# A change to a kernel

A Trainium2 kernel in Tile. Each change is traced through the code before it is run; then its result is given, and at the end why.

## The inputs

From the reference program:

~~~python
D_MODEL = 1024
BATCH = 1
SEQ = 2048
DEPTH = 2
N_MEM = 256
N_MIXERS = 2
N_A = (DEPTH + 1) // 2
N_B = DEPTH // 2
MIX_WIDTH = D_MODEL
MEM_HEADS = 4
MEM_HEAD_DIM = MIX_WIDTH // 4 // MEM_HEADS
MEM_WIDTH = MEM_HEADS * MEM_HEAD_DIM
MIXER_WIDTH = MIX_WIDTH - MEM_WIDTH
GLA_HEADS = 4
GLA_DV = MIXER_WIDTH // GLA_HEADS
GLA_DK = GLA_DV // 2
GLA_HK = GLA_HEADS * GLA_DK
GLA_GATE_RANK = 16
GLA_GATE_TAU = 16.0
GLA_CHUNK = 64
GLA_IN = 2 * GLA_HK + MIXER_WIDTH + GLA_GATE_RANK + MEM_WIDTH + MIX_WIDTH
DIL_GROUPS = ((128, 1), (512, 4), (2048, 16))
DIL_HEADS = 6
DIL_HEAD_DIM = MIXER_WIDTH // DIL_HEADS
DIL_IN = len(DIL_GROUPS) * 3 * MIXER_WIDTH + MEM_WIDTH + MIX_WIDTH
ROPE_THETA = 500000.0
ROPE_DIM = DIL_HEAD_DIM // 4
NORM_EPS = 1e-6
kernel_name = "hybrid_gla_dilated_memxattn"
_drawn_inputs = setup_inputs
def setup_inputs(seed: int = 0) -> dict:
    key = jax.random.key(seed)
    ks = jax.random.split(key, 16)
    f32 = jnp.float32
    nrm = lambda k, shape, scale: jax.random.normal(k, shape, f32) * scale
    return {
        "x": nrm(ks[0], (BATCH, SEQ, D_MODEL), 1.0),
        "mem": nrm(ks[1], (BATCH, N_MEM, D_MODEL), 1.0),
        "mem_norm_w": 1.0 + nrm(ks[2], (D_MODEL,), 0.02),
        "norm_w": 1.0 + nrm(ks[3], (DEPTH, D_MODEL), 0.02),
        "w_memkv": nrm(ks[4], (DEPTH, D_MODEL, 2 * MEM_WIDTH), D_MODEL ** -0.5),
        "w_out": nrm(ks[5], (DEPTH, MIX_WIDTH, D_MODEL), MIX_WIDTH ** -0.5),
        "w_in_a": nrm(ks[6], (N_A, D_MODEL, GLA_IN), D_MODEL ** -0.5),
        "w_gate_up": nrm(ks[7], (N_A, GLA_GATE_RANK, GLA_HK), GLA_GATE_RANK ** -0.5),
        "b_gate": nrm(ks[8], (N_A, GLA_HK), 0.1),
        "gla_norm_w": 1.0 + nrm(ks[9], (N_A, GLA_DV), 0.02),
        "w_in_b": nrm(ks[10], (N_B, D_MODEL, DIL_IN), D_MODEL ** -0.5),
        "final_norm_w": 1.0 + nrm(ks[11], (D_MODEL,), 0.02),
    }
def setup_inputs(seed=0):
    import zlib
    import numpy as np
    out = dict(_drawn_inputs(seed))
    spreads = {}
    factors = {'mem_norm_w': 8.0,
     'norm_w': 3.057,
     'b_gate': 2.872,
     'gla_norm_w': 5.984,
     'final_norm_w': 2.829}
    for name, (base, spread) in spreads.items():
        noise = np.random.default_rng([zlib.crc32(name.encode()), seed]).standard_normal(out[name].shape)
        drawn = base * np.exp(spread * noise) if base else spread * noise
        out[name] = __import__('jax').numpy.asarray(drawn.astype(out[name].dtype))
    for name, factor in factors.items():
        out[name] = (out[name] * factor).astype(out[name].dtype)
    return out
~~~

## The kernel

This version passes the check below. Parts that the changes do not touch are left out, as marked.

~~~python
import math
from contextlib import ExitStack
import concourse.bass as bass
import concourse.tile as tile
from concourse import mybir
F32 = mybir.dt.float32
F32R = mybir.dt.float32r
F16 = mybir.dt.float16
BF16 = mybir.dt.bfloat16
I32 = mybir.dt.int32
AF = mybir.ActivationFunctionType
ALU = mybir.AluOpType
AX = mybir.AxisListType
P = 128
T = 2048
D = 1024
KT = 8
NB = 16
# ... lines 19 to 28 left out
MANUAL = ("PE", "DVE", "Activation", "Pool")
SUMS_AT = (6, 8, 10, 12, 13, 14)
SWAP = [(i + 16) % 32 for i in range(32)]
def trunk(ctx, tc, a, out):
    nc = tc.nc
    PE, V, A, G, SY = nc.tensor, nc.vector, nc.scalar, nc.gpsimd, nc.sync
    uid = [0]
    def tl(pool, shape, dt, tag):
        uid[0] += 1
        return pool.tile(shape, dt, name=f"{tag}_{uid[0]}", tag=tag)
    def pool(name, bufs=1, side="left", space=None):
        kw = {"space": space} if space is not None else {"side": side}
        return tc.tile_pool(name=name, bufs=bufs, **kw)
# ... lines 42 to 49 left out
    sp = ctx.enter_context(pool("small", 4))
    stg = ctx.enter_context(pool("stg", 1))
# ... lines 52 to 74 left out
    one1 = col()
    G.memset(one1, 1.0)
    def bcast_row(ap, n):
        return bass.AP(tensor=ap.tensor, offset=ap.offset, ap=[[0, P], [1, n]])
    def pow2(dst_s, dst_inv, src, lo, target):
        e = tl(sp, [P, 1], F32, "p2e")
        V.tensor_scalar(out=e, in0=src, scalar1=lo, scalar2=None, op0=ALU.max)
        V.tensor_scalar(out=e.bitcast(I32), in0=e.bitcast(I32), scalar1=0x7F800000,
                        scalar2=None, op0=ALU.bitwise_and)
        V.tensor_scalar(out=dst_inv, in0=e, scalar1=1.0 / target, scalar2=None, op0=ALU.mult)
# ... lines 85 to 89 left out
    def norm_scale(raw, junk, cps, dve_sq=False):
# ... lines 91 to 99 left out
        V.tensor_tensor(out=rb, in0=rm[:, 0:1], in1=rm[:, 1:2], op=ALU.add)
        tot = bank(cps)[:, 0:1]
        PE.matmul(tot, ones, rb, start=True, stop=True)
        s = tl(sp, [P, 1], F32, "ws")
        A.activation(out=s, in_=tot, func=AF.Ln, bias=tiny)
        A.activation(out=s, in_=s, func=AF.Exp, scale=-0.5, bias=lscale)
        V.tensor_scalar(out=s.bitcast(I32), in0=s.bitcast(I32), scalar1=0x7F800000, scalar2=None,
                        op0=ALU.bitwise_and)
        inv = col()
        V.reciprocal(inv, s)
        return s, inv
    def load_w(wt, srcs, n, invh, staging, tag, cps, dve_sq=False):
        raw = tl(staging, [P, KT, n], F32, tag)
        for c0, ap in srcs:
# ... lines 114 to 117 left out
        s, inv = norm_scale(raw, [wt[:, 1, 4 * i:4 * i + 4, :].bitcast(BF16) for i in range(2)], cps, dve_sq)
        for i in range(2):
            ks = slice(4 * i, 4 * i + 4)
# ... lines 121 to 129 left out
    def rstd_of(ss, n, dim):
        t = tl(sp, [P, n], F32, f"rs{n}")
        A.activation(out=t, in_=ss, func=AF.Ln, scale=1.0 / dim, bias=eps)
        A.activation(out=t, in_=t, func=AF.Exp, scale=-0.5)
        return t
    def rowss(x, junkp):
        j = tl(junkp, [P, D], BF16, "e")
        ss = tl(sp, [P, 1], F32, "ss")
        A.activation(out=j, in_=x, func=AF.Square, accum_out=ss)
# ... lines 139 to 146 left out
    def split_P(src, n, hl, pt):
        fl = hl.rearrange("p a n -> p (a n)")
        hi, lo = fl[:, :n], fl[:, n:2 * n]
        A.activation(out=hi, in_=src, func=AF.Copy)
# ... lines 151 to 154 left out
    def mm3(o, sh, sl, mh, ml, first, last):
        PE.matmul(o, sh, mh, start=first, stop=False)
        PE.matmul(o, sh, ml, start=False, stop=False)
        PE.matmul(o, sl, mh, start=False, stop=last)
# ... lines 159 to 162 left out
    def mem_kv(i, memT, spools):
# ... lines 164 to 169 left out
        for j, w in ((0, wk), (1, wv)):
# ... lines 171 to 178 left out
            tot = colsum(rm)
            s = tl(sp, [P, 1], F32, "ws")
            inv = col()
# ... lines 182 to 188 left out
    def load_mem(i, pl, invs, iq, flip=False):
# ... lines 190 to 199 left out
        V.tensor_scalar(out=sc, in0=iq, scalar1=invs[0], scalar2=0.125 / SQ, op0=ALU.mult, op1=ALU.mult)
        ov = col()
# ... lines 202 to 206 left out
        A.activation(out=q2[:, :, 0, :], in_=tv, func=AF.Copy, scale=SQ)
        V.scalar_tensor_tensor(out=q2[:, :, 1, :], in0=tv, scalar=SQ, in1=q2[:, :, 0, :], op0=ALU.mult,
                               op1=ALU.subtract)
# ... lines 210 to 217 left out
    def mem_scores(mem, qmT, wk, tg, hls):
        kk, kl, vm, sc, nsc, ov = mem
# ... lines 220 to 222 left out
        for hh in range(2):
# ... lines 224 to 237 left out
            hl = tl(hls[hh][0], [P, 2, 512], F16, hls[hh][1]) if isinstance(hls[hh], tuple) else hls[hh]
            ps.append(split_P(p_, 512, hl, p_.bitcast(F16).rearrange("p (a n) -> p a n", n=P)))
        return ps, den
    def mem_pv(mem, sd, om, po):
        kk, kl, vm, sc, nsc, ov = mem
# ... lines 243 to 245 left out
        for hh in range(2):
            pth, ptl = ps[hh]
            for jj in range(2):
                j = hh * 2 + jj
                for m in range(2):
                    ts = slice((jj * 2 + m) * P, (jj * 2 + m + 1) * P)
# ... lines 252 to 257 left out
        V.tensor_scalar(out=den, in0=den, scalar1=ov, scalar2=None, op0=ALU.mult)
        A.activation(out=om, in_=o[:, 256:512], func=AF.Copy)
        V.tensor_tensor(out=om, in0=o[:, 0:256], in1=om, op=ALU.add)
        omv = om.rearrange("p (h d) -> p h d", h=4)
        V.tensor_tensor(out=omv, in0=omv, in1=den.unsqueeze(2).to_broadcast([P, 4, 64]), op=ALU.mult)
    def silu(ps, n, inv, neg, dst, wk, etag="e"):
        e = tl(wk, [P, 512], F32, etag)
        for c0 in range(0, n, 512 if len(inv) == 1 else 256):
            j = c0 // 256
            w = min(n, 512) if len(inv) == 1 else 256
            V.tensor_scalar(out=e[:, c0:c0 + w], in0=ps[:, c0:c0 + w], scalar1=neg[j], scalar2=87.0,
                            op0=ALU.mult, op1=ALU.min)
        A.activation(out=e[:, :n], in_=e[:, :n], func=AF.Exp)
        A.activation(out=e[:, :n], in_=e[:, :n], func=AF.Ln, bias=one1)
        A.activation(out=e[:, :n], in_=e[:, :n], func=AF.Exp, scale=-1.0)
        for c0 in range(0, n, 512 if len(inv) == 1 else 256):
            j = c0 // 256
            w = min(n, 512) if len(inv) == 1 else 256
            V.scalar_tensor_tensor(out=dst[:, c0:c0 + w], in0=ps[:, c0:c0 + w], scalar=inv[j],
                                   in1=e[:, c0:c0 + w], op0=ALU.mult, op1=ALU.mult)
    def neg_of(inv):
        t = col()
        V.tensor_scalar(out=t, in0=inv, scalar1=-1.0, scalar2=None, op0=ALU.mult)
# ... lines 281 to 284 left out
    x1_d = tl(dram, [T, D], F32, "x1d")
# ... lines 286 to 297 left out
    wp = pa_ctx.enter_context(pool("wpa", 5))
# ... lines 299 to 301 left out
    def norm_w_scaled(i, p_, apply=True):
# ... lines 303 to 305 left out
        V.tensor_reduce(out=m, in_=nwb, axis=AX.X, op=ALU.max, apply_absolute_value=True)
        s = tl(sp, [P, 1], F32, "ws")
        inv = col()
# ... lines 309 to 313 left out
        V.tensor_scalar(out=nwb, in0=nwb, scalar1=s, scalar2=None, op0=ALU.mult)
        return nwb, inv
    with ExitStack() as c1:
# ... lines 317 to 321 left out
        def load_x(b):
            xt = tl(k1, [P, D], F32, "x")
            SY.dma_start(xt, x[b * P:(b + 1) * P, :])
            return xt
        def lw1(c0, n, spool, tag="stg"):
# ... lines 327 to 330 left out
        def ga(b):
            xt = xts.pop(b)
# ... lines 333 to 337 left out
            def emit(k0, k1_, t):
                hi = hT[:, 0, k0:k1_, :].rearrange("p k n -> p (k n)")
# ... lines 340 to 366 left out
        V.tensor_reduce(out=bmix, in_=gnw, axis=AX.X, op=ALU.max, apply_absolute_value=True)
        wgu = tl(k0, [96, 384], F32R, "wgu")
        A.activation(out=wgu, in_=wraw, func=AF.Copy)
        V.tensor_tensor(out=wgu[64:96, :], in0=wraw[64:96, :], in1=wgu[64:96, :].bitcast(F32),
                        op=ALU.subtract)
# ... lines 372 to 395 left out
        def pre_a(b, hT):
# ... lines 397 to 429 left out
            br = bank(ps_g)
# ... lines 431 to 487 left out
        def gla2(b, r, aq, S):
# ... lines 489 to 504 left out
            ss = tl(sp, [P, 4], F32, "ss4")
            oj = tl(k2, [P, DV], BF16, "oj")
            for h in range(HA):
                A.activation(out=oj, in_=ob[h // 2][:, (h % 2) * DV:(h % 2 + 1) * DV], func=AF.Square,
                             accum_out=ss[:, h:h + 1])
# ... lines 510 to 526 left out
        for b in range(NB):
# ... lines 528 to 554 left out
            if 2 <= b < 7:
                c0 = 1552 if b == 2 else 1808 + (b - 3) * 256
                w2.append(load_w256(w_in_a[:, c0:c0 + 256], invh0, wp, stg if b % 2 else sga))
    ch = ctx.enter_context(ExitStack())
    h2p = ch.enter_context(pool("h2p", 1, "right"))
    h2T = tl(h2p, [P, 2, KT, T], F16, "h2T")
    with ExitStack() as c2:
# ... lines 562 to 568 left out
        V.tensor_scalar(out=bmix, in0=bmix, scalar1=14.0, scalar2=None, op0=ALU.mult)
        bv = tl(sp, [P, 1], F32, "rm")
        V.tensor_scalar(out=bv, in0=kvi[0][1], scalar1=2.0 ** 14, scalar2=None, op0=ALU.mult)
        V.tensor_tensor(out=bmix, in0=bv, in1=bmix, op=ALU.max)
# ... lines 573 to 582 left out
        def a2_gate(hT):
            sg = tl(k1, [P, D], F32, "sg")
# ... lines 585 to 594 left out
            it = tl(sp, [P, 1], F32, "itok")
            pow2(st, it, gm, 2.0 ** -40, 2.0 ** 14)
            return sg, st, it
        def a2_branch(b, om, sg, st):
# ... lines 599 to 605 left out
            def emit(k0, k1_, t):
                hi = bT[:, 0, k0:k1_, :].rearrange("p k n -> p (k n)")
# ... lines 608 to 612 left out
        def a2_out(b, bT, it):
            cj = tl(sp, [P, 4], F32, "cj")
            V.tensor_scalar(out=cj, in0=iwo, scalar1=it, scalar2=None, op0=ALU.mult)
            xt = tl(k1, [P, D], F32, "x")
# ... lines 617 to 627 left out
        def a2_h2(b, xt):
# ... lines 629 to 631 left out
            if 0 < b < NB - 2:
                hl = as_[:, 2:4].rearrange("p a b n -> p (a b n)")
# ... lines 634 to 638 left out
            def emit(k0, k1_, t):
                tv = t.rearrange("p (k n) -> p k n", n=P)
                hi = h2T[:, 0, k0:k1_, b * P:(b + 1) * P]
# ... lines 642 to 686 left out
        gt = a2_gate(hT)
        xt = None
        for b in range(NB):
            bT = a2_branch(b, om, gt[0], gt[1])
            it = gt[2]
            if b + 1 < NB:
                hT, om = a2_q(b + 1)
                gt = a2_gate(hT)
# ... lines 695 to 699 left out
            xt = xo
# ... lines 701 to 703 left out
    def mm_bank():
        turn[0] += 1
        return bank(ps_x if turn[0] % 3 == 0 else ps_mm)
# ... lines 707 to 717 left out
    wp = c3.enter_context(pool("wpb", 6))
# ... lines 719 to 721 left out
    def pair_raw(c0s, now=True):
# ... lines 723 to 731 left out
    def pair_sq(d):
        d["w"] = [tl(wp, [P, 2, KT, P], F16, "w") for _ in range(d["m"])]
        d["rm"] = tl(sp, [P, 2], F32, "rm")
        for j in range(d["m"]):
            A.activation(out=d["w"][j][:, 1].bitcast(BF16), in_=d["raw"][:, :, j * P:(j + 1) * P], func=AF.Square,
                         accum_out=d["rm"][:, j:j + 1])
    def pair_sum(d, cps, common=False):
# ... lines 739 to 744 left out
        tot = bank(cps)[:, 0:n]
        PE.matmul(tot, ones, rb, start=True, stop=True)
        d["sc"] = tl(sp, [P, n], F32, f"ws{n}")
        A.activation(out=d["sc"], in_=tot, func=AF.Ln, bias=tiny)
        A.activation(out=d["sc"], in_=d["sc"], func=AF.Exp, scale=-0.5, bias=lscale)
    def pair_scale(d):
        n, m, s = d["n"], d["m"], d["sc"]
        V.tensor_scalar(out=s.bitcast(I32), in0=s.bitcast(I32), scalar1=0x7F800000, scalar2=None,
                        op0=ALU.bitwise_and)
        inv = col(n)
        V.reciprocal(inv, s)
        V.tensor_scalar(out=inv, in0=inv, scalar1=invh1, scalar2=None, op0=ALU.mult)
# ... lines 757 to 763 left out
        A.activation(out=d["w"][j][:, 0], in_=d["raw"][:, :, j * P:(j + 1) * P], func=AF.Copy, scale=d["s"][j])
    def pair_lo(d, j):
        w = d["w"][j]
        V.scalar_tensor_tensor(out=w[:, 1], in0=d["raw"][:, :, j * P:(j + 1) * P], scalar=d["s"][j], in1=w[:, 0],
                               op0=ALU.mult, op1=ALU.subtract)
# ... lines 769 to 771 left out
    def proj_t(w, c):
        t = mm_bank()
        cs = slice(c * 512, (c + 1) * 512)
# ... lines 775 to 784 left out
    with ExitStack() as cv:
        cv.enter_context(tc.manual_schedule(engines={mybir.EngineType.PE}))
# ... lines 787 to 796 left out
        def quad(i, k, hl, x, n=1):
# ... lines 798 to 826 left out
        def set_raw(c0):
            raw = tl(stg, [P, KT, 256], F32, "stg")
# ... lines 829 to 837 left out
            V.tensor_tensor(out=d["inv"], in0=d["inv"], in1=invh1, op=ALU.mult)
# ... lines 839 to 842 left out
        def set_split(d):
            n = COMBOS[d["at"]]
            if d["at"] in (2, 4, 6):
                d["t"] = tl(wp, [P, 2, 2, 4, P], F16, "w")
# ... lines 847 to 849 left out
            A.activation(out=w[:, 0], in_=d["src"][n], func=AF.Copy, scale=d["s"])
            V.scalar_tensor_tensor(out=w[:, 1], in0=d["src"][n], scalar=d["s"], in1=w[:, 0], op0=ALU.mult,
                                   op1=ALU.subtract)
        def sblock(w, cc, sc, side, done):
            ops = {"A11": (0, 0), "A12": (0, 1), "A22": (1, 1), "S3": (1, 0)}
            def product(i, an):
                o = mm_bank()
                wt = w[COMBOS[i]]
                for k in range(4):
# ... lines 859 to 863 left out
                    mm3(ov_, wt[:, 0, k], wt[:, 1, k], *mv, k == 0, k == 3)
                return o
            def added(out, ps, e):
                V.scalar_tensor_tensor(out=out, in0=ps, scalar=sc, in1=e, op0=ALU.mult, op1=ALU.add)
            c11, u1 = c2(), c2()
            A.activation(out=c11, in_=product(0, "A11"), func=AF.Copy, scale=sc)
# ... lines 870 to 873 left out
            A.activation(out=c22, in_=product(2, "S1"), func=AF.Copy, scale=sc)
# ... lines 875 to 877 left out
            G.tensor_tensor(out=c12, in0=u1, in1=c22, op=ALU.add)
            G.tensor_tensor(out=c22, in0=c21, in1=c22, op=ALU.add)
# ... lines 880 to 890 left out
        def out_v(u, h, c, t):
            g = u[1]
            vh = tl(vv_, [P, 2, 512], F16, "vh")
            hi, lo = fold(vh[:, 0], g), fold(vh[:, 1], g)
            A.activation(out=hi, in_=perm(t, g), func=AF.Copy)
            (G if h else V).tensor_tensor(out=lo, in0=perm(t, g), in1=hi, op=ALU.subtract)
# ... lines 897 to 906 left out
        def out_gate(h, c, t):
            e = c2()
            V.tensor_scalar(out=e, in0=t, scalar1=-1.0, scalar2=87.0, op0=ALU.mult, op1=ALU.min)
            A.activation(out=e, in_=e, func=AF.Exp)
            A.activation(out=e, in_=e, func=AF.Ln, bias=one1)
            A.activation(out=e, in_=e, func=AF.Exp, scale=-1.0)
            V.tensor_tensor(out=t, in0=t, in1=e, op=ALU.mult)
            SY.dma_start(sg_d[h][:, c * 512:(c + 1) * 512], t)
        def out_q(c, pr, t):
            qv = tl(c2p, [P, 2, 512], F16, "c2")
            A.activation(out=qv[0:64, 0], in_=t[0:64], func=AF.Copy, scale=SQ)
            A.activation(out=qv[64:128, 1], in_=t[64:128], func=AF.Copy, scale=SQ)
# ... lines 919 to 924 left out
        def mem_q(p_):
            if p_ < NB:
# ... lines 927 to 929 left out
        def mem_a(p_):
            sds[p_] = mem_scores(mem1, qms.pop(p_), mk, ("mp", "mpt"), ((mk, "mh0"), (mk, "mh1")))
        def mem_b(p_):
            if p_ % 4 == 0:
                onats[p_ // 4] = [tl(mk, [P, 2, 256], F32, f"om{x}") for x in range(2)]
            mem_pv(mem1, sds.pop(p_), onats[p_ // 4][(p_ % 4) // 2][:, p_ % 2, :], ps_o)
# ... lines 936 to 939 left out
        def mem_out(c):
            for pr in range(2):
                sg = msg[c][pr]
# ... lines 943 to 946 left out
                V.tensor_tensor(out=sg, in0=t2, in1=sg, op=ALU.mult)
                SY.dma_start(br_d[c][:, :, 6 + pr, :], sg.rearrange("p (n t) -> p n t", n=4))
# ... lines 949 to 951 left out
        def gate4(c):
            t = proj_t(wg4["w"][0], c)
            e, sg = c2(), c2()
            V.tensor_scalar(out=e, in0=t, scalar1=gneg4, scalar2=87.0, op0=ALU.mult, op1=ALU.min)
            A.activation(out=e, in_=e, func=AF.Exp)
            A.activation(out=e, in_=e, func=AF.Ln, bias=one1)
            A.activation(out=e, in_=e, func=AF.Exp, scale=-1.0)
            V.scalar_tensor_tensor(out=sg, in0=t, scalar=wg4["inv"][0], in1=e, op0=ALU.mult, op1=ALU.mult)
            SY.dma_start(sg_d[4][:, c * 512:(c + 1) * 512], sg)
# ... lines 961 to 967 left out
        mem1 = load_mem(1, mc, kvi[1], wq["inv"][0], True)
        wg4 = pair_raw([GATE2[0]])
        load_s(slice(0, 4))
# ... lines 971 to 974 left out
        gneg4 = neg_of(wg4["inv"][0])
# ... lines 976 to 981 left out
        load_s(slice(4, 6))
# ... lines 983 to 999 left out
        after = None
        for n, (kind, key, c0) in enumerate(sets):
            if kind == "v":
                fsc[key] = col()
                V.tensor_scalar(out=fsc[key], in0=cur["inv"], scalar1=1.0 / SQ, scalar2=None, op0=ALU.mult)
            end = n + 1 == len(sets)
            for cc in range(2):
                p_ = n * 2 + cc - 1
                def side(i):
# ... lines 1009 to 1022 left out
                    elif cc == 1 and i < 2:
# ... lines 1024 to 1026 left out
                    if i == 4:
                        if 0 <= p_ - 1 < NB:
# ... lines 1029 to 1031 left out
                    if i == 5 and 0 <= p_ < NB:
                        mem_a(p_)
                        mem_q(p_ + 1)
                    if i == 1 and 1 < p_ < NB + 2 and p_ % 4 == 1:
# ... lines 1036 to 1042 left out
                sblock(cur["w"], cc, cur["inv"] if kind == "g" else SQ, side, done)
                if end:
                    for hl in range(2):
                        SY.dma_start(h2T[:, hl, 0:4, H * cc + 512:H * cc + 1024],
                                     a21_d[:, hl, :, cc * 512:(cc + 1) * 512])
            cur, nxt = nxt, nx[0]
    c4 = c3.enter_context(ExitStack())
    c4.enter_context(tc.manual_schedule(engines={mybir.EngineType.PE}))
    cb = c4.enter_context(pool("cb", 1))
# ... lines 1052 to 1054 left out
    rope = [tl(cb, [P, T // 2], F32, f"rope{x}") for x in range(2)]
    for x in range(2):
        for q in range(2):
            for y in range(2):
                SY.dma_start(rope[x][64 * q + 32 * y:64 * q + 32 * y + 32, :], a["rope"][64 * q + 32 * x:64 * q + 32 * x + 32, :])
    gk = c4.enter_context(pool("gk", 1))
    pk = c4.enter_context(pool("pk", 4))
    vp = c4.enter_context(pool("vp", 2))
    bk = c4.enter_context(pool("bk", 1))
    qp = c4.enter_context(pool("qp", 2))
    def load_v(n, x):
        u, i = heads[n]
        if x == 0:
            hds[n]["v"] = tl(vp, [P, 4, 2, 4, P], F16, "v")
        SY.dma_start(hds[n]["v"][:, x], v_d[u[0], u[1], i][:, x])
    def evac(t, j, c, g, dst, X):
        r0 = 64 * (c // 2) + 32 * j
        A.activation(out=X[r0:r0 + 32, :], in_=t[0:32, :], func=AF.Copy)
        hi = gdst(dst[:, 0, :], g, c)
        A.activation(out=hi, in_=perm(t, g), func=AF.Copy, scale=SQ)
        V.scalar_tensor_tensor(out=gdst(dst[:, 1, :], g, c), in0=perm(t, g), scalar=SQ, in1=hi, op0=ALU.mult,
                               op1=ALU.subtract)
    def rope_a(c, X):
        cs = slice(c * 512, (c + 1) * 512)
        W = tl(bk, [P, 512], F32, "rw")
        V.stream_shuffle(W, X, SWAP)
        G.tensor_tensor(out=W, in0=W, in1=rope[1][:, cs], op=ALU.mult)
        V.tensor_tensor(out=X, in0=X, in1=rope[0][:, cs], op=ALU.mult)
        return W
    def rope_b(g, X, W):
        V.tensor_tensor(out=W, in0=X, in1=W, op=ALU.add)
        A.activation(out=fold(X.bitcast(F16)[:, 0:512], g), in_=perm(W, g), func=AF.Copy, scale=SQ)
    def rope_c(c, g, dsts, X, W):
        hl = X.bitcast(F16).rearrange("p (a n) -> p a n", a=2)
        hi, lo = fold(hl[:, 0], g), fold(hl[:, 1], g)
        V.scalar_tensor_tensor(out=lo, in0=perm(W, g), scalar=SQ, in1=hi, op0=ALU.mult, op1=ALU.subtract)
        for y in range(2):
            for j in range(2):
                r0 = 64 * y + 32 * j
                for x in range(2):
                    V.tensor_copy(gdst(dsts[j][0:32, x, :], g, c + 2 * y), fold(hl[r0:r0 + 32, x], g))
    def att_scores(hd, step, mid=None):
        u = hd["u"]
        nph, nb = GROUPS[u[1]]
        q, k_ = hd["qk"]
        sc, nsc = hd["sc"], hd["nsc"]
        js = [step * 2, step * 2 + 1]
        ns = hd["ns"]
        if js[0] % ns == 0:
            hd["st"][js[0] // ns] = tl(sp, [P, 2 * ns], F32, f"st{ns}")
        st = hd["st"][js[0] // ns]
        jc = js[0] % ns
        s = bank(ps_g)
        mx = tl(sp, [P, 2], F32, "mx")
        pm = tl(pk, [P, 512], F32, "pm")
        ws = []
        at = 0
        slots = []
        for jj, j in enumerate(js):
            w = 2 if j % nb > 0 else 1
            ws.append(w)
            o = s[:, at:at + w * P]
            qs = slice(j * P, (j + 1) * P)
            ks = slice((j + 1 - w) * P, (j + 1) * P)
            mm3(o, q[:, 0, qs], q[:, 1, qs], k_[:, 0, ks], k_[:, 1, ks], True, True)
            slots += [(jj, hf, at // P + hf) for hf in range(w)]
            at += w * P
        at = 0
        for jj, w in enumerate(ws):
            V.tensor_tensor_reduce(out=pm[:, at:at + w * P], in0=s[:, at:at + w * P],
                                   in1=masks["mw" if w == 2 else "mf"], scale=1.0,
                                   scalar=NEG, op0=ALU.add, op1=ALU.max, accum_out=mx[:, jj:jj + 1])
            at += w * P
        V.tensor_scalar(out=st[:, jc:jc + 2], in0=mx, scalar1=nsc, scalar2=LSP, op0=ALU.mult, op1=ALU.add)
        if mid:
            mid()
        at = 0
        for jj, j in enumerate(js):
            p_ = pm[:, at:at + ws[jj] * P]
            at += ws[jj] * P
            A.activation(out=p_, in_=p_, func=AF.Exp, scale=sc, bias=st[:, jc + jj:jc + jj + 1],
                         accum_out=st[:, ns + jc + jj:ns + jc + jj + 1])
        pth, ptl = split_P(pm[:, :at], at, tl(pk, [P, 2, 512], F16, "ph"), tl(pk, [P, 8, P], F16, "pt"))
        runs = []
        for jj, hf, sl in slots:
            kb = js[jj] - ws[jj] + 1 + hf
            if ws == [2, 2] and sl == 2:
                runs[-1][2] += 1
            else:
                runs.append([kb, sl, 1, js[jj] % 4])
        if len(runs) == 3 and ws == [2, 2]:
            runs = [runs[0], runs[2], runs[1]]
        hd["pv"][step] = (pth, ptl, runs)
    def att_pv(hd, step):
        u, vt = hd["u"], hd["v"]
        pth, ptl, runs = hd["pv"].pop(step)
        j2 = step % 2
        if j2 == 0:
            hd["ob"] = bank((ps_o, ps_tr)[step // 2 % 2])
        ob = hd["ob"]
        for r_, (kb, sl, n, j) in enumerate(runs):
            x, y = (kb // 4, kb % 4) if u[1] == 0 else (kb % 4, kb // 4)
            cs = slice(sl * P, (sl + n) * P)
            mm3(ob[:, j * P:(j + n) * P], vt[:, x, 0, y], vt[:, x, 1, y], pth[:, cs], ptl[:, cs],
                j2 == 0 and r_ == 0, j2 == 1 and r_ == len(runs) - 1)
        if j2 == 1:
            j4 = step // 2
            osb = tl(*((bk, [P, 512], F32, "rw") if hd["ns"] < 16 and j4 % 2 else (gk, [P, 512], F32, "osb")))
            V.tensor_copy(osb, ob)
            if hd["ns"] == 16:
                SY.dma_start(o_d[hd["h"]][u[1]][:, j4 * 512:(j4 + 1) * 512], osb)
            else:
                hd["osb"][j4] = osb
    def att_stats(hd, x):
        u, h, ns = hd["u"], hd["h"], hd["ns"]
        g = u[1]
        nph, nb = GROUPS[g]
        t = bank(ps_tr)
        PE.transpose(t[:2 * ns, :P], hd["st"][x], ident)
        stT = tl(gk, [32, P], F32, "stT")[0:2 * ns, :]
        return hd, x, t, stT
    def stats_out(hd, x, t, stT):
        u, h, ns = hd["u"], hd["h"], hd["ns"]
        g = u[1]
        nph, nb = GROUPS[g]
        n = 16 // nph
        V.tensor_copy(stT.rearrange("p (r l) -> p r l", r=n), t[:2 * ns, :P].rearrange("p (l r) -> p r l", r=n))
        for s_ in range(2):
            rows = stT[s_ * ns:(s_ + 1) * ns, :].rearrange("p (r l) -> p r l", r=n)
            dv = st_d[h][s_, g, :].rearrange("(r f b l) -> f b r l", r=n, f=nph, b=nb)
            if g == 0:
                SY.dma_start(dv[0][x * ns:(x + 1) * ns], rows)
            elif g == 1:
                for p_ in range(nph):
                    SY.dma_start(dv[p_], rows[p_ * 4:(p_ + 1) * 4])
            else:
                SY.dma_start(st_d[h][s_, g, :].rearrange("(q l) -> q l", q=16), stT[s_ * 16:(s_ + 1) * 16, :])
    def prep_load(h, c=None):
        n = P if c is None else 32
        l0 = 0 if c is None else 32 * c
        nm = tl(gk, [16, 3, P], F32, "nm")[:, :, 0:n]
        dn = tl(gk, [16, 3, P], F32, "dn")[:, :, 0:n]
        for s_, t in ((0, nm), (1, dn)):
            SY.dma_start(t, st_d[h][s_].rearrange("g (q l) -> q g l", q=16)[:, :, l0:l0 + n])
        return h, c, n, nm, dn
    def prep_mix(d):
        h, c, n, nm, dn = d
        mn = tl(gk, [16, P], F32, "mn")[:, 0:n]
        V.tensor_tensor(out=mn, in0=nm[:, 0, :], in1=nm[:, 1, :], op=ALU.min)
        V.tensor_tensor(out=mn, in0=mn, in1=nm[:, 2, :], op=ALU.min)
        for g in range(3):
            V.tensor_tensor(out=nm[:, g, :], in0=mn, in1=nm[:, g, :], op=ALU.subtract)
        A.activation(out=nm, in_=nm, func=AF.Exp)
        return h, c, n, nm, dn, mn
    def prep_out(h, c, n, nm, dn, mn):
        V.tensor_tensor(out=dn, in0=dn, in1=nm, op=ALU.mult)
        V.tensor_tensor(out=mn, in0=dn[:, 0, :], in1=dn[:, 1, :], op=ALU.add)
        V.tensor_tensor(out=mn, in0=mn, in1=dn[:, 2, :], op=ALU.add)
        V.reciprocal(mn, mn)
        for g in range(3):
            V.scalar_tensor_tensor(out=nm[:, g, :], in0=nm[:, g, :], scalar=fsc[h // 2, g][0:16, :], in1=mn,
                                   op0=ALU.mult, op1=ALU.mult)
        fv = f_d[h].rearrange("c g (q l) -> g q c l", q=16)
        for g in range(3):
            if c is None:
                SY.dma_start(fv[g], nm[:, g, :].rearrange("q (c l) -> q c l", c=4))
            else:
                SY.dma_start(fv[g][:, c], nm[:, g, :])
    def item_og(h, c, osb=None):
        cs = slice(c * 512, (c + 1) * 512)
        sg = tl(bk, [P, 512], F32, "sg")
        SY.dma_start(sg, sg_d[h][:, cs])
        og = tl(gk, [P, 3, 512], F32, "og")
        if h < 5:
            SY.dma_start(og[:, 0, :], o_d[h][0][:, cs])
        SY.dma_start(og[:, 1, :].rearrange("p (f l) -> p f l", f=4), gdst(o_d[h][1], 1, c))
        SY.dma_start(og[:, 2, :].rearrange("p (f l) -> p f l", f=16), gdst(o_d[h][2], 2, c))
        return h, c, sg, og
    def item_fb(h, c):
        fb = tl(gk, [P, 3, 16, 32], F32, "fb")
        src = f_d[h][c, 0, :]
        SY.dma_start(fb.rearrange("p g q l -> p (g q l)"),
                     bass.AP(tensor=src.tensor, offset=src.offset, ap=[[0, P], [1, 1536]]))
        return fb
    def item_mul(it, fb, osb=None):
        h, c, sg, og = it
        o0 = og[:, 0, :] if osb is None else osb
        G.tensor_tensor(out=fb[:, 2], in0=og[:, 2, :].rearrange("p (q l) -> p q l", q=16),
                        in1=fb[:, 2], op=ALU.mult)
        V.tensor_tensor(out=fb[:, 0], in0=o0.rearrange("p (l q) -> p q l", q=16),
                        in1=fb[:, 0], op=ALU.mult)
        f1v = fb[:, 1].rearrange("p (r f) l -> p r f l", f=4)
        G.tensor_tensor(out=f1v, in0=og[:, 1, :].rearrange("p (f l r) -> p r f l", f=4, r=4),
                        in1=f1v, op=ALU.mult)
    def item_sum(it, fb, osb=None):
        h, c, sg, og = it
        acc = fb[:, 0]
        f1v = fb[:, 1].rearrange("p (r f) l -> p r f l", f=4)
        V.tensor_tensor(out=acc, in0=acc, in1=fb[:, 2], op=ALU.add)
        V.tensor_tensor(out=acc, in0=acc, in1=fb[:, 1], op=ALU.add)
        sv = sg.rearrange("p (l q) -> p q l", q=16)
        V.tensor_tensor(out=sv, in0=acc, in1=sv, op=ALU.mult)
        if osb is None:
            SY.dma_start(br_d[c][:, :, h, :], sg.rearrange("p (n t) -> p n t", n=4))
        return sg
    NH = len(heads)
# ... lines 1261 to 1269 stand in the diff
    def pv(at):
        att_pv(hds[at // 8], at % 8)
    todo = {}
    def later(s, f, *a_):
        todo.setdefault(s, []).append(lambda: f(*a_))
    preps, items = {}, {}
    def mixes(s):
        h, x = divmod(s - 35, 24)
        if not 0 <= h < 5:
            if s < NS:
                return
            h, x = 4, s - 131
        step = 4 if h < 4 else 3
        if x == 0:
            later(s + 1, stats_out, *att_stats(hds[3 * h + 2], 0))
        if x == 1:
            preps[h] = prep_load(h)
        if x == 2:
            preps[h] = prep_mix(preps[h])
        if x == 3:
            prep_out(*preps.pop(h))
        if h == 4:
            x += 1
        for y in range(4):
            if x == 7 + step * y:
                item_mul(*items[y])
            if x == 8 + step * y:
                item_sum(*items.pop(y))
        for y in range(4):
            if x == 8 + step * (y - 1):
                items[y] = (item_og(h, y), item_fb(h, y))
    with ExitStack() as c5:
        c5.enter_context(tc.manual_schedule(engines={getattr(mybir.EngineType, e_) for e_ in MANUAL}))
        chunk = None
        for s in range(NS):
            n, e = divmod(s, 8)
# ... lines 1306 to 1312 left out
            if s % 4 == 0 and s > 0:
                pn, pc = (s - 1) // 8, (s // 4 - 1) % 2
                pg, pq = heads[pn][0][1], hds[pn]["qk"]
                W = rope_a(pc, rx)
            if s >= 13:
                pv(s - 13)
            if s % 4 == 0 and s > 0:
                rope_b(pg, rx, W)
            if s >= 13 and (s - 13) % 8 == 7 and (s - 13) // 8 % 3 < 2:
                later(s, stats_out, *att_stats(hds.pop((s - 13) // 8), 0))
            u, i = heads[n]
            if e == 0:
                d = wcur
                sc = col()
                V.tensor_scalar(out=sc, in0=d["inv"][0], scalar1=d["inv"][1],
                                scalar2=(128.0 ** -0.5) / (SQ * SQ), op0=ALU.mult, op1=ALU.mult)
                hds[n] = dict(u=u, h=u[0] * 2 + i, sc=sc, nsc=neg_of(sc), pv={}, st={}, osb={},
                              ns=16 if n + 1 < NH else 4, qk=[tl(qp, [P, 2, T], F16, nm) for nm in ("q", "k")])
# ... lines 1331 to 1334 left out
            if s % 4 == 0 and s > 0:
                rope_c(pc, pg, pq, rx, W)
            if e % 4 == 0:
                rx = tl(bk, [P, 512], F32, "rx")
            chunk = (t, e % 2, c, u[1], hds[n]["qk"][e % 2], rx)
            for f in todo.pop(s, []):
                f()
            m = wnext["m"]
            if n > 0 and e < m:
                pair_load(wnext, e)
            if e == 2:
                pair_sq(wnext)
            if e == 3:
                pair_sum(wnext, ps_tr)
                later(s + 1, pair_scale, wnext)
                later(s + 1, pair_hi, wnext, 0)
                later(s + 2, pair_lo, wnext, 0)
                if m > 1:
                    later(s + 2, pair_hi, wnext, 1)
                    later(s + 3, pair_lo, wnext, 1)
            if e > 3:
                load_v(n, e - 4)
            mixes(s)
            wcur = wnext
        evac(*chunk)
        W = rope_a(1, rx)
        rope_b(0, rx, W)
        rope_c(1, 0, hds[NH - 1]["qk"], rx, W)
    WSH = [P, 4, 256]
# ... lines 1364 to 1372 stand in the diff
    gt = {}
    def gate_half(x):
        c, hf = divmod(x, 2)
        if hf == 0:
            gt[c] = mm_bank()
        w = wg5["w"][0]
        cs = slice(c * 512, (c + 1) * 512)
# ... lines 1380 to 1535 stand in the diff
    c = {}
    c["ident"] = np.eye(P, dtype=f)
    i = np.arange(P)
    c["tri"] = (((i[:, None] >= 64) & (i[:, None] <= i[None, :])).astype(f)
                - ((i[:, None] < 64) & (i[:, None] > i[None, :])).astype(f)) / f(16)
    c["rev"] = (i[:, None] > i[None, :]).astype(f) / f(16)
    c["ind"] = ((i[:, None] // 64) <= np.arange(2)[None, :]).astype(f) / f(16)
    c["cmask"] = (i[:, None] <= i[None, :]).astype(np.int32)
    half = 16
    inv = f(500000.0) ** (-np.arange(half, dtype=f) / f(half))
    tok = np.arange(T)
    ang = tok.astype(f)[None, :] * inv[:, None]
    co, si = np.cos(ang), np.sin(ang)
    tab = np.concatenate([co, co, -si, si], axis=0)
    c["rope"] = np.concatenate([tab[:, :T // 2], tab[:, T // 2:]], axis=0).astype(f)
    def mask(qt, kt):
        d = qt[:, None] - kt[None, :]
        return np.where((d >= 0) & (d <= P), f(0), f(NEG)).astype(f)
    c["mf"] = mask(i, i)
    c["mw"] = mask(i + P, np.arange(256))
    return c
_INS = {
    "x": (T, D), "mem": (NMEM, D), "mem_norm_w": (D,), "norm_w": (2, D), "w_memkv": (2, D, 512),
    "w_out": (2, D, D), "w_in_a": (D, 2832), "w_gate_up": (16, 384), "b_gate": (1, 384),
    "gla_norm_w": (1, DV), "w_in_b": (D, 8192), "final_norm_w": (D,),
}
def kernel(**inputs):
# ... lines 1563 to 1572 left out
    out = nc.dram_tensor("out_0", (T, D), F32, kind="ExternalOutput").ap()
# ... lines 1574 to 1576 left out
    return r.results[0]["out_0"].reshape(1, T, D)
~~~

## The check

Each version is built for the chip and then run in the instruction-level simulator with its race detector on. The run must end, and the outputs must be finite and agree with the reference within bounds. A version can fail by a data race, a semaphore race, a deadlock, NaN or inf, wrong values, a read of memory that it has not written, or a refusal by the build. The simulator fills memory that was never written with NaN and refuses most reads of bytes that still belong to an earlier tile. Tile gives a tile its slot at its first write; tiles of one tag take their slots in the order in which the code first writes them, while other ready work may be reordered; a deadlock over slots is found when the kernel is built.

## Change 1, to the kernel above

~~~diff
--- before.py
+++ after.py
@@ -1261,9 +1261,16 @@
     NS = 8 * NH
     hds, live = {}, {}
     wcur, wnext = cur, nxt
-    def gate_silu(t, c):
+    def gate_e(t):
+        e = tl(bk, [P, 512], F32, "rx")
+        V.tensor_scalar(out=e, in0=t, scalar1=gneg5, scalar2=87.0, op0=ALU.mult, op1=ALU.min)
+        A.activation(out=e, in_=e, func=AF.Exp)
+        A.activation(out=e, in_=e, func=AF.Ln, bias=one1)
+        A.activation(out=e, in_=e, func=AF.Exp, scale=-1.0)
+        return e
+    def gate_out(t, c, e):
         sg = tl(bk, [P, 512], F32, "sg2")
-        silu(t, 512, [wg5["inv"][0]], [gneg5], sg, bk, "rx")
+        V.scalar_tensor_tensor(out=sg, in0=t, scalar=wg5["inv"][0], in1=e, op0=ALU.mult, op1=ALU.mult)
         SY.dma_start(sg_d[5][:, c * 512:(c + 1) * 512], sg)
     def scores(at, mid=None):
         att_scores(hds[at // 8], at % 8, mid)
@@ -1364,9 +1371,11 @@
     def wo_raw(j, t):
         SY.dma_start(t, a["w_out"][1, :, j * 256:(j + 1) * 256].rearrange("(k p) n -> p k n", p=P))
         return t
-    def wo_split(raw, hi, lo):
+    def wo_hi(raw, hi, lo):
         A.activation(out=hi, in_=raw, func=AF.Copy)
+    def wo_lo(raw, hi, lo):
         V.tensor_tensor(out=lo, in0=raw, in1=hi.bitcast(F32), op=ALU.subtract)
+    c4.enter_context(tc.manual_schedule(engines={getattr(mybir.EngineType, e_) for e_ in MANUAL}))
     last = hds[NH - 1]
     wg5 = wcur
     gneg5 = neg_of(wg5["inv"][0])
@@ -1380,156 +1389,203 @@
         for k in range(4 * hf, 4 * hf + 4):
             mm3(gt[c], w[:, 0, k], w[:, 1, k], h2T[:, 0, k, cs], h2T[:, 1, k, cs], k == 0, k == KT - 1)
         if hf == 1:
-            gate_silu(gt.pop(c), c)
+            t = gt.pop(c)
+            later(NS + now[0] + 1, gate_out, t, c, gate_e(t))
     def load_br(p_):
         for k0, k1 in ((0, 5), (6, 8)):
             o = 0 if k0 == 0 else 5
             SY.dma_start(brs[p_ % 2][:, o:o + k1 - k0], br_d[p_ // 4][:, p_ % 4, k0:k1])
+    now = [0]
     raws = {0: wo_raw(0, tl(stg, [P, KT, 256], F32, "stg"))}
     wo0 = [tl(wp, WSH, F32R, "w") for _ in range(4)]
-    its, fbs, pre, b5s = {}, {}, {}, {}
+    its, fbs, pre, b5s, fs = {}, {}, {}, {}, {}
+    brs = [t[:, 0:(KT - 1) * P].rearrange("p (k n) -> p k n", k=KT - 1) for t in rope]
+    P1, P2 = [(0, 256), (256, 256)], [(512, 512)]
+    def split_later(x, *a_):
+        wo_hi(*a_)
+        later(NS + x + 1, wo_lo, *a_)
+    def w_split(x, j, kh):
+        ks = slice(4 * kh, 4 * kh + 4)
+        if j == 0:
+            hl = wo0[kh], wo0[2 + kh]
+        elif j == 1:
+            hl = [w[:, ks] for w in wo1]
+        else:
+            hl = [w[:, ks, (j - 2) * 256:(j - 1) * 256] for w in wo2]
+        split_later(x, raws[j][:, ks], *hl)
+    def last_load(c):
+        pre[c] = prep_load(5, c)
+        its[c] = item_og(5, c)
+    def last_mix(c):
+        pre[c] = prep_mix(pre[c])
+    def last_out(c):
+        prep_out(*pre.pop(c))
+        fbs[c] = item_fb(5, c)
+    def last_mul(c):
+        its[c] = its[c], fbs.pop(c), last["osb"].pop(c)
+        item_mul(*its[c])
+    def last_sum(c, x):
+        sg = item_sum(*its.pop(c))
+        b5s[c] = tl(vp, [P, 2, 512], F32R, "v")
+        split_later(x, sg, b5s[c][:, 0], b5s[c][:, 1])
+    def open_f():
+        global_ = dict()
+        f0 = c4.enter_context(pool("f0", 1, "right"))
+        fp = c4.enter_context(pool("fp", 3, "right"))
+        fw = tl(wp, [P, D], F32, "w")
+        SY.dma_start(fw, bcast_row(a["final_norm_w"], D))
+        return (fp, fw, [tl(f0, [P, KT, 512], F32R, nm) for nm in ("wh2", "wl2")],
+                [tl(f0, [P, 2, KT - 1, P], F32R, f"bhl{y}") for y in range(2)])
+    x1v = x1_d.rearrange("(b p) d -> b p d", p=P)
+    ov = out.rearrange("(b p) d -> b p d", p=P)
+    def load_b(p_, br=True):
+        if br:
+            load_br(p_)
+        xt = tl(fp, [P, D], F32, "x")
+        SY.dma_start(xt, x1v[p_])
+        fs[p_] = dict(p=p_, x=xt, b=bhls[p_ % 3], ss=tl(sp, [P, 4], F32, "ss4"), n=0, t={},
+                      e=tl(pk, [P, D], BF16, "pm"))
+    def split_b(p_, x):
+        split_later(x, brs[p_ % 2], bhls[p_ % 3][:, 0], bhls[p_ % 3][:, 1])
+    def wcol(k, lo, c0, n):
+        if c0 < 256:
+            return wo0[2 * lo + k // 4][:, k % 4, c0:c0 + n]
+        if c0 < 512:
+            return wo1[lo][:, k, c0 - 256:c0 - 256 + n]
+        return wo2[lo][:, k, c0 - 512:c0 - 512 + n]
+    def f_main(d, parts, t=None):
+        t = mm_bank() if t is None else t
+        d["t"][parts[0]] = t
+        lo_ = parts[0][0]
+        for c0, n in parts:
+            for k in range(KT - 1):
+                w = k if k < 5 else k + 1
+                mm3(t[:, c0 - lo_:c0 - lo_ + n], d["b"][:, 0, k], d["b"][:, 1, k], wcol(w, 0, c0, n),
+                    wcol(w, 1, c0, n), k == 0 and c0 == lo_, False)
+    def f_fin(d, parts):
+        t = d["t"].pop(parts[0])
+        lo_, hi_ = parts[0][0], parts[-1][0] + parts[-1][1]
+        b5 = b5s[d["p"] // 4]
+        ts = slice(d["p"] % 4 * P, (d["p"] % 4 + 1) * P)
+        for c0, n in parts:
+            mm3(t[:, c0 - lo_:c0 - lo_ + n], b5[:, 0, ts], b5[:, 1, ts], wcol(5, 0, c0, n), wcol(5, 1, c0, n),
+                False, c0 + n == hi_)
+        cs = slice(lo_, hi_)
+        V.tensor_tensor(out=d["x"][:, cs], in0=t[:, :hi_ - lo_], in1=d["x"][:, cs], op=ALU.add)
+        A.activation(out=d["e"][:, cs], in_=d["x"][:, cs], func=AF.Square,
+                     accum_out=d["ss"][:, d["n"]:d["n"] + 1])
+        d["n"] += 1
+    def f_end(d, w=D):
+        tot = tl(sp, [P, 1], F32, "ss")
+        V.tensor_reduce(out=tot, in_=d["ss"][:, :d["n"]], axis=AX.X, op=ALU.add)
+        r = rstd_of(tot, 1, D)
+        xt = d["x"]
+        for c0 in range(0, D, w):
+            cs = slice(c0, c0 + w)
+            V.scalar_tensor_tensor(out=xt[:, cs], in0=xt[:, cs], scalar=r, in1=fw[:, cs], op0=ALU.mult,
+                                   op1=ALU.mult)
+            SY.dma_start(ov[d["p"]][:, cs], xt[:, cs])
     for x in range(14):
+        now[0] = x
         if x < 10:
             scores(NS - 10 + x)
         if x < 13:
             pv(NS - 13 + x)
+        for f in todo.pop(NS + x, []):
+            f()
+        if x < 4:
+            mixes(NS + x)
         if x == 4:
-            stats_out(*att_stats(hds.pop(NH - 2), 0))
-        if x < 4:
-            for f in todo.pop(NS + x, []):
-                f()
-            mixes(NS + x)
-        if x == 7:
-            f_main(fs[0], P1)
-        if x == 9:
-            f_main(fs[1], P1)
+            later(NS + 5, stats_out, *att_stats(hds.pop(NH - 2), 0))
         for y in ((0, 1), (2, 3), (4,), (5,), (6,), (7,))[x] if x < 6 else ():
             gate_half(y)
-        c, odd = divmod(x - 3, 2)
-        if 0 <= c < 4 and not odd:
-            stats_out(*att_stats(last, c))
-        c, odd = divmod(x - 4, 2)
-        if x == 1:
-            brs = [t[:, 0:(KT - 1) * P].rearrange("p (k n) -> p k n", k=KT - 1) for t in rope]
-            for y in range(2):
-                load_br(y)
-        if 0 <= c < 4:
-            if not odd:
-                pre[c] = prep_load(5, c)
-                its[c] = item_og(5, c)
-            else:
-                prep_out(*prep_mix(pre.pop(c)))
-                fbs[c] = item_fb(5, c)
-        c, odd = divmod(x - 6, 2)
-        if 0 <= c < 4 and not odd:
-            it = its.pop(c), fbs.pop(c), last["osb"].pop(c)
-            item_mul(*it)
-            sg = item_sum(*it)
-            b5s[c] = tl(vp, [P, 2, 512], F32R, "v")
-            wo_split(sg, b5s[c][:, 0], b5s[c][:, 1])
-        if x in (1, 2):
-            kh = x - 1
-            wo_split(raws[0][:, 4 * kh:4 * kh + 4], wo0[kh], wo0[2 + kh])
-        if x == 2:
-            raws[1] = wo_raw(1, tl(stg, [P, KT, 256], F32, "stg"))
-            wo1 = [tl(qp, [P, KT, 256], F32R, nm) for nm in ("q", "k")]
-        if x in (4, 5):
-            ks = slice(4 * (x - 4), 4 * (x - 3))
-            wo_split(raws[1][:, ks], wo1[0][:, ks], wo1[1][:, ks])
-        if x == 4:
-            raws[2] = wo_raw(2, tl(vp, [P, KT, 256], F32, "v"))
-        if x == 6:
-            raws[3] = wo_raw(3, tl(stg, [P, KT, 256], F32, "stg"))
-        if x == 5:
-            ch.close()
-            f0 = c4.enter_context(pool("f0", 1, "right"))
-            fp = c4.enter_context(pool("fp", 3, "right"))
-            wo2 = [tl(f0, [P, KT, 512], F32R, nm) for nm in ("wh2", "wl2")]
-            x1v = x1_d.rearrange("(b p) d -> b p d", p=P)
-            ov = out.rearrange("(b p) d -> b p d", p=P)
-            fw = tl(wp, [P, D], F32, "w")
-            SY.dma_start(fw, bcast_row(a["final_norm_w"], D))
-            bhls = [tl(f0, [P, 2, KT - 1, P], F32R, f"bhl{y}") for y in range(2)]
-            def load_b(p_, br=True):
-                if br:
-                    load_br(p_)
-                xt = tl(fp, [P, D], F32, "x")
-                SY.dma_start(xt, x1v[p_])
-                wo_split(brs[p_ % 2], bhls[p_ % 3][:, 0], bhls[p_ % 3][:, 1])
-                return dict(p=p_, x=xt, b=bhls[p_ % 3], ss=tl(sp, [P, 4], F32, "ss4"), n=0, t={},
-                            e=tl(pk, [P, D], BF16, "pm"))
-            def wcol(k, lo, c0, n):
-                if c0 < 256:
-                    return wo0[2 * lo + k // 4][:, k % 4, c0:c0 + n]
-                if c0 < 512:
-                    return wo1[lo][:, k, c0 - 256:c0 - 256 + n]
-                return wo2[lo][:, k, c0 - 512:c0 - 512 + n]
-            def f_main(d, parts, t=None):
-                t = mm_bank() if t is None else t
-                d["t"][parts[0]] = t
-                lo_ = parts[0][0]
-                for c0, n in parts:
-                    for k in range(KT - 1):
-                        w = k if k < 5 else k + 1
-                        mm3(t[:, c0 - lo_:c0 - lo_ + n], d["b"][:, 0, k], d["b"][:, 1, k], wcol(w, 0, c0, n),
-                            wcol(w, 1, c0, n), k == 0 and c0 == lo_, False)
-            def f_fin(d, parts):
-                t = d["t"].pop(parts[0])
-                lo_, hi_ = parts[0][0], parts[-1][0] + parts[-1][1]
-                b5 = b5s[d["p"] // 4]
-                ts = slice(d["p"] % 4 * P, (d["p"] % 4 + 1) * P)
-                for c0, n in parts:
-                    mm3(t[:, c0 - lo_:c0 - lo_ + n], b5[:, 0, ts], b5[:, 1, ts], wcol(5, 0, c0, n), wcol(5, 1, c0, n),
-                        False, c0 + n == hi_)
-                cs = slice(lo_, hi_)
-                V.tensor_tensor(out=d["x"][:, cs], in0=t[:, :hi_ - lo_], in1=d["x"][:, cs], op=ALU.add)
-                A.activation(out=d["e"][:, cs], in_=d["x"][:, cs], func=AF.Square,
-                             accum_out=d["ss"][:, d["n"]:d["n"] + 1])
-                d["n"] += 1
-            def f_mm(d, parts):
-                f_main(d, parts)
-                f_fin(d, parts)
-            def f_end(p_, d, w):
-                tot = tl(sp, [P, 1], F32, "ss")
-                V.tensor_reduce(out=tot, in_=d["ss"][:, :d["n"]], axis=AX.X, op=ALU.add)
-                r = rstd_of(tot, 1, D)
-                xt = d["x"]
-                for c0 in range(0, D, w):
-                    cs = slice(c0, c0 + w)
-                    V.scalar_tensor_tensor(out=xt[:, cs], in0=xt[:, cs], scalar=r, in1=fw[:, cs], op0=ALU.mult,
-                                           op1=ALU.mult)
-                    SY.dma_start(ov[p_][:, cs], xt[:, cs])
-            P1, P2 = [(0, 256), (256, 256)], [(512, 512)]
-            fs = {}
-        if x in (6, 7):
-            fs[x - 6] = load_b(x - 6, False)
-        if x in (7, 8, 9, 10):
-            j, kh = divmod(x - 7, 2)
-            ks = slice(4 * kh, 4 * kh + 4)
-            wo_split(raws[2 + j][:, ks], *(w[:, ks, j * 256:(j + 1) * 256] for w in wo2))
-        if x == 10:
-            bhls.append(tl(qp, [P, 2, KT - 1, P], F32R, "q"))
-            fs[2] = load_b(2)
+        if x in (7, 9):
+            f_main(fs[(x - 7) // 2], P1)
         if x in (11, 12):
             f_main(fs[x - 11], P2, bank(ps_g))
         if x == 13:
             f_main(fs[2], P1)
+        if x in (3, 5, 7, 9):
+            later(NS + x + 1, stats_out, *att_stats(last, (x - 3) // 2))
+        if x == 1:
+            load_br(0)
+            load_br(1)
+        if x in (1, 2):
+            w_split(x, 0, x - 1)
+        if x == 3:
+            raws[1] = wo_raw(1, tl(stg, [P, KT, 256], F32, "stg"))
+            wo1 = [tl(qp, [P, KT, 256], F32R, nm) for nm in ("q", "k")]
+        if x == 4:
+            raws[2] = wo_raw(2, tl(vp, [P, KT, 256], F32, "v"))
+        if x == 5:
+            ch.close()
+            fp, fw, wo2, bhls = open_f()
+            last_load(0)
+            w_split(x, 1, 0)
+        if x == 6:
+            wo_hi(brs[0], bhls[0][:, 0], None)
+            wo_lo(brs[0], bhls[0][:, 0], bhls[0][:, 1])
+            w_split(x, 1, 1)
+            load_b(0, False)
+            load_b(1, False)
+            load_br(2)
+        if x == 7:
+            last_mix(0)
+            split_b(1, x)
+            w_split(x, 2, 0)
+            raws[3] = wo_raw(3, tl(stg, [P, KT, 256], F32, "stg"))
+        if x == 8:
+            last_out(0)
+            w_split(x, 2, 1)
+        if x == 9:
+            w_split(x, 3, 0)
+        if x == 10:
+            last_mul(0)
+            w_split(x, 3, 1)
+        if x == 11:
+            last_sum(0, x)
+            last_load(1)
+            bhls.append(tl(qp, [P, 2, KT - 1, P], F32R, "q"))
+            load_b(2, False)
+            split_b(2, x)
+        if x == 13:
+            last_mix(1)
     for p_ in range(NB):
-        d = fs.pop(p_)
+        x = 14 + p_
+        d = fs[p_]
+        for f in todo.pop(NS + x, []):
+            f()
         if p_ < 3:
             f_fin(d, P1)
         else:
-            f_mm(d, P1)
+            f_main(d, P1)
+            f_fin(d, P1)
+        if p_ > 0:
+            f_end(fs.pop(p_ - 1))
         if p_ < 2:
             f_fin(d, P2)
         elif p_ + 1 < NB:
-            f_mm(d, P2)
+            f_main(d, P2)
+            f_fin(d, P2)
         else:
-            f_mm(d, [(512, 256)])
-            f_mm(d, [(768, 256)])
-        f_end(p_, d, D if p_ + 1 < NB else 512)
-        if p_ + 3 < NB:
-            fs[p_ + 3] = load_b(p_ + 3)
+            for c0 in (512, 768):
+                f_main(d, [(c0, 256)])
+                f_fin(d, [(c0, 256)])
+            f_end(d, 512)
+        if 2 < p_ + 2 < NB:
+            load_b(p_ + 2)
+        if 2 < p_ + 1 < NB:
+            split_b(p_ + 1, x)
+        if p_ in (2, 6, 10):
+            last_mul(p_ // 4 + 1)
+        if p_ in (3, 7, 11):
+            last_sum(p_ // 4 + 1, x)
+        if p_ in (3, 7):
+            last_load(p_ // 4 + 2)
+        if p_ in (4, 8):
+            last_mix(p_ // 4 + 1)
+        if p_ in (0, 5, 9):
+            last_out(p_ // 4 + 1)
 def _constants():
     import numpy as np
     f = np.float32
~~~

### Trace

1. The diff, hunk by hunk.
 - `gate_silu` becomes `gate_e` (tag "rx" of `bk`) and `gate_out` (tag "sg2"), which runs one trip later.
 - `wo_split` becomes `wo_hi` (Activation) and `wo_lo` (DVE). `c4.enter_context(tc.manual_schedule(engines=... MANUAL))` puts PE, DVE, Activation and Pool of the tail in written order.
 - `gate_half` defers `gate_out` through `later(NS + now[0] + 1, ...)`. The dict `fs`, the list `now` and the views `brs` are set up earlier.
 - New helpers: `split_later`, `w_split`, `last_load/mix/out/mul/sum`, `open_f`, `split_b`. `load_b`, `f_main`, `f_fin` and `f_end` move outward.
 - The 14-trip loop and the `NB` loop are re-timed. Tags touched include "osb" and "rw" (outputs of the last head), "sg", "og", "fb", "v", "w", "q", "k", "stT". Banks touched: `ps_tr`, `ps_g` and the `mm_bank` pair.
 - `att_pv` is not in the diff.

2. Names. `gate_half` reads `now[0]`; `now = [0]` runs before the loop. `fp, fw, wo2, bhls` are bound at x = 5, and their first readers are at x = 6 (`bhls`, `fp`), x = 7 (`wo2`) and p_ = 1 (`fw`). `wo1` is bound at x = 3 and first used at x = 5. `global_ = dict()` does nothing. `h2T` is last read by `gate_half(7)` at x = 5, written ahead of `ch.close()`. No name is missing.

3. Gate. Trip 0 runs `gate_half(0)` and `gate_half(1)`; `gate_e` writes "rx" and `gate_out` is filed for NS + 1. Trip 1 pops it before `gate_half(2)` and `gate_half(3)`, so the read of "rx" precedes the next first write of "rx". c = 2 is made at x = 3 and consumed at x = 4; c = 3 at 5 and 6. The one slot of `bk` "rx" is enough. `sg_d[5]` chunk 0 is stored at x = 1 and read by `last_load(0)` at x = 5.

4. Statistics. `scores(NS - 10 + x)` gives the last head steps 0 and 1 at x = 2 and 3, so `st[0]` is complete at `att_stats(last, 0)` in trip 3. The same holds for chunks 1, 2, 3 at x = 5, 7, 9. Is `ps_tr` overrun? At x = 3 `pv` runs step 6, which opens `ob` in `ps_tr` until x = 4, and `att_stats` takes another `ps_tr` bank. In the main loop at s = 35, `pv(22)` is also step 6 and `mixes` then calls `att_stats` with `ob` open, with PE in manual order. That needs two banks for the same reason, so two exist. At x = 4 the todo list evacuates the first transpose before the one for `NH - 2` is written; at x = 7 and 8 the count is again two. This closes.

5. "sg" in `bk`, one slot. `last_load(0)` fills it at x = 5; its last reader is `wo_lo` from `last_sum(0)`, filed for NS + 12. `last_load(1)` at x = 11 writes "sg" by a DMA on SY, which is not in the manual set. Does any manual instruction before that `wo_lo` need the new "sg"? Between them stand only the high half of `split_b(2)` and the `pv` at x = 12, neither of which reads it. No cycle. Before trip 5, `mixes(NS + 3)` has h = 4 and x = 16, raised to 17, so `item_sum` of y = 3 is written at trip 3, before `last_load(0)`.

6. "v" in `vp`, two slots. The tile of head NH - 2 is last read at x = 4, and `raws[2]` takes that slot. `raws[2]` is last read by the `wo_lo` filed for NS + 9, so `b5s[0]` at x = 11 finds it free.

7. The outputs of the last head. `att_pv` writes:
 `osb = tl(*((bk, [P, 512], F32, "rw") if hd["ns"] < 16 and j4 % 2 else (gk, [P, 512], F32, "osb")))`
 `V.tensor_copy(osb, ob)`.
 The last head has `ns=4`, so j4 = 0 and 2 take `gk` "osb", and j4 = 1 and 3 take `bk` "rw". `gk = c4.enter_context(pool("gk", 1))` and `bk` likewise give one slot per tag.
 With `pv(NS - 13 + x)` and NS a multiple of 8, the step of the last head is x - 5. The copy comes on odd steps: j4 = 0 at x = 6, j4 = 1 at x = 8, j4 = 2 at x = 10, j4 = 3 at x = 12.

8. Who frees these slots? With ns = 4 there is no store to `o_d`; `hd["osb"][j4] = osb` keeps the tile, and the only reader is `item_mul`: `V.tensor_tensor(out=fb[:, 0], in0=o0.rearrange(...), ...)`. The old code called it for c = 0 at x = 6 and for c = 1 at x = 8, right after each copy. The new code calls `last_mul(0)` at x = 10 and `last_mul(1)` at p_ = 2.

9. Question: at x = 10, does the read of osb 0 come before the first write of osb 2? In the loop body `if x < 13: pv(NS - 13 + x)` stands near the top, and `if x == 10: last_mul(0)` near the bottom. DVE's written order in trip 10 is therefore `tensor_copy(osb[2], ob)`, then the deferred work, then the `item_mul` read of osb 0. The copy is the first write of osb 2, so it needs the single "osb" slot. That slot is released only after the `item_mul` read, which is a DVE instruction later in the order.

10. Could the scheduler swap the two? The new `manual_schedule` line covers "DVE" through MANUAL and stays open until c4 ends, so DVE keeps the written order. Could another "osb" slot exist? The tag is used only with `gk`, and bufs is 1. The copy waits for a release that stands behind it on its own engine: a cycle on every schedule.

11. The same for "rw". osb 1 is written at x = 8 and osb 3 at x = 12, while `last_mul(1)` is at p_ = 2, which is trip 16. This second cycle has the same shape and would be met if the first were absent.

12. The rest, briefly. `fs[0]` gets P1 at x = 7 and P2 at x = 11, `fs[1]` at 9 and 12, `fs[2]` P1 at 13, and each `f_fin` pops an existing key. `last_sum(1)` at p_ = 3 with its low half at p_ = 4 precedes `f_fin` of p_ = 4 in the written order. `load_b(3)` at p_ = 1 and `split_b(3)` at p_ = 2 agree with `brs[1]`. Tile sizes in `open_f` are those of the old block, so no space is added.

13. Weighing. No data race, missing name or unwritten read appeared. The slot cycle on `gk` "osb" in trip 10 is certain: copy of j4 = 2 ahead of the sole reader of j4 = 0, one slot, DVE in written order. The "rw" cycle is the next in line. A deadlock over slots is found when the kernel is built, so the forecast is a deadlock reported by the build, before any value is computed.

Verdict before the run: it deadlocks (chance of passing: 3 in 100).

### Result

The version deadlocked.

~~~text
DeadlockException: Deadlock detected!
Tile sg_3742_26557 (needed by I-26558, InstDMACopy from kernel.py::1226) is waiting for a slot of tag 'sg' of pool 'bk' (bufs=1); all of that tag's slots are held by sg_3692_26226.
Tile x_3755_26700 (needed by I-26701, InstDMACopy from kernel.py::1445) is waiting for a slot of tag 'x' of pool 'fp' (bufs=3); all of that tag's slots are held by x_3702_26273, x_3705_26277, x_3745_26563.
Tile dn_3773_26855 (needed by I-26857, InstDMACopy from kernel.py::1198) is waiting for a slot of tag 'dn' of pool 'gk' (bufs=1); all of that tag's slots are held by dn_3741_26554.
Tile osb_3736_26505 (needed by I-26506, InstTensorCopy from kernel.py::1163) is waiting for a slot of tag 'osb' of pool 'gk' (bufs=1); all of that tag's slots are held by osb_3700_26261.
Tile nm_3772_26854 (needed by I-26856, InstDMACopy from kernel.py::1198) is waiting for a slot of tag 'nm' of pool 'gk' (bufs=1); all of that tag's slots are held by nm_3740_26553.
Tile og_3775_26860 (needed by I-26861, InstDMACopy from kernel.py::1230) is waiting for a slot of tag 'og' of pool 'gk' (bufs=1); all of that tag's slots are held by og_3743_26559.
If the tiles on a line above must be live at the same time, raise bufs= for their tag or give some of them another tag.
  line 1630, in kernel: with tile.TileContext(nc, schedule_with_timeline_sim=True) as tc, ExitStack() as ctx:
~~~

## Trying a fix

Steps 7 to 11 found this fault. The waiting `osb_3736_26505` (`InstTensorCopy`) is j4 = 2 of the last head, and its holder `osb_3700_26261` is j4 = 0. The later `last_mul` calls need four live outputs. After trip 6 the `bk` tags "rx" and "sg2" stand idle.

~~~diff
--- before.py
+++ after.py
@@ -1160,5 +1160,5 @@
         if j2 == 1:
             j4 = step // 2
-            osb = tl(*((bk, [P, 512], F32, "rw") if hd["ns"] < 16 and j4 % 2 else (gk, [P, 512], F32, "osb")))
+            osb = tl(*((bk, [P, 512], F32, ("rw", "rx", "sg2")[j4 - 1]) if hd["ns"] < 16 and j4 > 0 else (gk, [P, 512], F32, "osb")))
             V.tensor_copy(osb, ob)
             if hd["ns"] == 16:
~~~

The four outputs then use "osb", "rw", "rx" and "sg2", one each. `gate_out` of c = 3 finishes with "rx" and "sg2" in trip 6, before the copies of trips 10 and 12. Shapes match, so no space is added. The waits on "sg", "x", "dn", "nm" and "og" look like consequences, since their releases stand behind the blocked copy. The remaining risk is a second cycle through a left-out pool or bank count, or a late hazard in the re-timed tail. Chance of passing: 87 in 100.

The patched version passed the check.

The pass confirms that four separate slots remove the wait, and it ran with both parts of the new tag choice together. Four live outputs are more than the calls need: `last_mul(0)` in trip 10 stands before the copy of j4 = 3 in trip 12, so at most three outputs are live at once, and by the written order j4 = 3 could have taken "osb" again. The patched version was not run on a chip. The patch cures the fault and keeps every re-timed call and the added `manual_schedule`. It gives up nothing of the change. It rests on "rx" and "sg2" staying idle after trip 6. No other printed line needs the same repair.

## Why change 1 failed

The rule that decides the case is the check's: a tile takes its slot at its first write. The fixed order on DVE comes from the code, through the added `manual_schedule` over MANUAL. With every slot of the tag held, a first write therefore cannot stand ahead, in that fixed order, of the read that must release the slot.

In the kernel before the change, `item_mul` ran at x = 6 and x = 8, ahead of the copies at x = 10 and x = 12 that reuse the two tags.

On a chip. The build stops while the instructions are being ordered, so no program exists and nothing reaches a chip.

The trace in hindsight. The forecast was right, and steps 9 and 10 decided it. Counts that hold: copies at x = 6, 8, 10, 12; NS = 144; `mixes(NS + 3)` gives h = 4 and x = 16, raised to 17; `last_mul(1)` falls in trip 16.

Step 4 inferred two `ps_tr` banks from the main loop, as the pool's line is left out. The second cycle of step 11, on "rw", was never met by itself, since the build stopped first. The patched version lacks it, because j4 = 3 goes to "sg2". Its pass also bears out the findings of steps 3 to 6 and 12 in the lines that it shares.

To carry over. When a change delays the reader of a tile and fixes engine order by `manual_schedule`, take for each tag the first write of each tile and the accesses of the earlier tiles that still hold the tag's slots. With every slot of the tag held, at least one of those tiles must have no access that waits for that first write, either by standing behind it on its engine or through a chain of waits over other engines.
